# A change to a kernel

A Trainium2 kernel in raw Bass. Each change is traced through the code before it is run; then its result is given, and at the end why.

## The inputs

From the reference program:

~~~python
D_MODEL = 1024
BATCH = 1
SEQ = 256
DEPTH = 2
D_MIX = D_MODEL
HEAD_DIM = 64
A_HEADS = 6
A_DIM = A_HEADS * HEAD_DIM
IDX_HEADS = 4
IDX_DIM = 64
TOPK_MAX = 256
Q_BLOCK = 128
B_HEADS = 6
B_DK = 64
B_DV = 64
B_DIM = B_HEADS * B_DV
HGRN_CHUNK = 64
C_GROUPS = 4
C_DIM = D_MIX - A_DIM - B_DIM
C_GROUP_DIM = C_DIM // C_GROUPS
C_CHUNK = 128
ROPE_THETA = 10000.0
F_DENSE = 2816
N_EXPERTS = 8
TOP_K = 2
F_EXPERT = 3584
N_DENSE = (DEPTH + 1) // 2
N_MOE = DEPTH // 2
EPS = 1e-6
IN_WIDTHS = (A_DIM, HEAD_DIM, HEAD_DIM, IDX_HEADS * IDX_DIM, IDX_DIM, IDX_HEADS, B_HEADS * B_DK, B_HEADS * B_DK, B_HEADS * B_DV, B_HEADS * B_DV, 2 * C_DIM)
IN_DIM = sum(IN_WIDTHS)
N_HEADS = 16
HEAD_DIM_2 = D_MODEL // N_HEADS
HD = N_HEADS * HEAD_DIM_2
ROT_DIM = HEAD_DIM_2 // 4
ROPE_THETA_2 = 500000.0
N_KV_GROUPS = 2
HEADS_PER_GROUP = N_HEADS // N_KV_GROUPS
CMP_LEN = 32
CMP_STRIDE = 16
CMP_HIDDEN = 256
SLC_LEN = 64
SLC_TOPK = 16
WIN = 512
D_FF = 2816
CONV_W = 3
RMS_EPS = 1e-6
def setup_inputs(seed=0):
    out = dict(first_inputs(seed))
    for name, value in second_inputs(seed + 1).items():
        if name != "x":
            out[name + "_2"] = value
    return out
def setup_inputs(seed=0):
    import zlib
    import numpy as np
    out = dict(_drawn_inputs(seed))
    spreads = {}
    factors = {'hgrn_out_norm': 5.776,
     'gmlp_vnorm_g': 6.969,
     'gmlp_vnorm_b': 5.397,
     'gmlp_b_s': 8.0,
     'a_norm_2': 4.771,
     'a_b_f_2': 2.905,
     'a_q_gain_2': 8.0,
     'a_k_gain_2': 7.431,
     'kv_norm_2': 8.0,
     'kc_pe_2': 8.0,
     'vc_pe_2': 62.87,
     'kc_gain_2': 22.422,
     'ks_gain_2': 8.0,
     'kw_gain_2': 8.0,
     'b_norm_2': 8.0,
     'b_b_gate_2': 47.689,
     'b_q_gain_2': 8.0,
     'f_norm_2': 2.732,
     'f_conv_b_2': 5.722}
    for name, (base, spread) in spreads.items():
        noise = np.random.default_rng([zlib.crc32(name.encode()), seed]).standard_normal(out[name].shape)
        drawn = base * np.exp(spread * noise) if base else spread * noise
        out[name] = __import__('jax').numpy.asarray(drawn.astype(out[name].dtype))
    for name, factor in factors.items():
        out[name] = (out[name] * factor).astype(out[name].dtype)
    return out
~~~

## The kernel

This version passes the check below. Parts that the changes do not touch are left out, as marked.

~~~python
from contextlib import ExitStack, contextmanager
import numpy as np
import concourse.bass as bass
from concourse import mybir
F32 = mybir.dt.float32
F32R = mybir.dt.float32r
I32 = mybir.dt.int32
U32 = mybir.dt.uint32
ALU = mybir.AluOpType
ACT = mybir.ActivationFunctionType
AX = mybir.AxisListType
P = 128
D = 1024
KC = D // P
T = 256
TB = T // P
HD = 64
# ... lines 18 to 29 left out
FA_DIM = 3 * D + HEADS2
# ... lines 31 to 34 left out
FG = 512
NT = FG // P
DG = 256
RAW = 6
HI = 4
SLOT = 2048
LEVELS = 7
AQ, AK, AV, IQ, IK, IW, BQ, BF, BI, BG, CU = 0, 384, 448, 512, 768, 832, 836, 1220, 1604, 1988, 2372
C_ID = 0
# ... lines 44 to 85 left out
        self.parts, self.nth, self.first, self.last, self._at = [], [], [], [], []
# ... lines 87 to 113 left out
    def got(self, sem, k=1):
        self.waited[sem] = self.waited.get(sem, 0) + k
        return self._value(self.waited[sem], sem)
    def sent(self, sem, k=1):
        self.signalled[sem] = self.signalled.get(sem, 0) + k
        return self._value(self.signalled[sem], sem)
    @contextmanager
    def loop(self, n, rates):
        before = (dict(self.waited), dict(self.signalled))
# ... lines 123 to 131 left out
def build(nc, a, consts, out):
    with ExitStack() as ctx:
        def semaphore(name):
            return ctx.enter_context(nc.semaphore(name))
# ... lines 136 to 157 left out
        overflow_pass, main_pass = Routed("over"), Routed("main")
        raw_full = [semaphore(f"raw_full{r}") for r in range(RAW)]
# ... lines 160 to 168 stand in the diff
        conv_free = semaphore("conv_free")
        cmp_free = semaphore("cmp_free")
        w_used = semaphore("w_used")
# ... lines 172 to 188 left out
        act_hi = semaphore("act_hi")
# ... lines 190 to 197 stand in the diff
        lb_ln = semaphore("lb_ln")
# ... lines 199 to 225 left out
        lin_evac = semaphore("lin_evac")
        rows_ready = semaphore("rows_ready")
# ... lines 228 to 235 left out
        cond_cols = semaphore("cond_cols")
# ... lines 237 to 257 left out
        dve_step = semaphore("dve_step")
# ... lines 259 to 273 stand in the diff
        ld_ws = semaphore("ld_ws")
        def sb(name, shape, dt=F32):
            return ctx.enter_context(nc.sbuf_tensor(name, shape, dt))
        with nc.sbuf_tensor("raw", [P, RAW, SLOT], F32) as raw:
            pass
        w_lo = sb("w_lo", [P, RAW, SLOT], F32R)
# ... lines 280 to 286 stand in the diff
        X = sb("X", [P, TB, D])
        with nc.sbuf_tensor("Z", [P, TB * FA_DIM], F32) as Zf:
            pass
        Z_lo = sb("Z_lo", [P, TB * FA_DIM], F32R)
        with nc.sbuf_tensor("mix", [P, TB, D], F32) as mix:
# ... lines 292 to 296 left out
        with nc.sbuf_tensor("arena", [P, 11520], F32) as arena:
            pass
        arena_r = sb("arena_r", [P, 11520], F32R)
        ps = ctx.enter_context(nc.psum_tensor("ps", [P, 8, 512], F32))
        ident = const[:, C_ID:C_ID + P]
# ... lines 302 to 305 left out
        H = Zf[:, 2048:4096].rearrange("p (b n) -> p b n", b=TB)
        H_lo = Z_lo[:, 2048:4096].rearrange("p (b n) -> p b n", b=TB)
        gain = Zf[:, 4096:5120]
# ... lines 309 to 319 left out
        sm = Cut(small)
        sumsq = sm(2)
        rstd = sm(2)
# ... lines 323 to 347 left out
        iw_half = sm(8, b=2)
        fa_logf = sm(32, b=2)
# ... lines 350 to 355 stand in the diff
# ... lines 356 to 426 left out
# ... lines 427 to 433 stand in the diff
# ... lines 434 to 481 left out
        def rows(w, c0, nk, f0, nf):
            return w[c0 * P:(c0 + nk) * P, f0:f0 + nf].rearrange("(k p) f -> p k f", p=P)
        def linear_slots(w, n):
            got = []
            for f0 in range(0, n, FG):
                nf = min(FG, n - f0)
                nk = KC if nf <= FG // 2 else KC // 2
                got += [(nk, nf, rows(w, c, nk, f0, nf)) for c in range(0, KC, nk)]
            return got
        block = ctx.enter_context(nc.Block())
# ... lines 492 to 505 stand in the diff
            s["kv"] = linear_slots(a["kv_w_2"], KV_DIM)
# ... lines 507 to 509 left out
            s["nsa_in"] = linear_slots(a["b_w_in_2"][0], NSA_DIM)
            s["nsa_out"] = linear_slots(a["b_w_out_2"][0], D)
# ... lines 512 to 518 stand in the diff
# ... lines 519 to 521 left out
        def gate_slot(g):
            return max(0, 3 * g - 1)
        LEN, BASE = [], {}
        for name in ORDER:
# ... lines 526 to 530 left out
            else:
# ... lines 532 to 541 stand in the diff
            got, sent = counts.got, counts.sent
            n = 0
            def load(src, nk, nf):
                nonlocal n
                r = n % RAW
                if n >= RAW:
                    sp.wait_ge(w_used, n - RAW + 1)
                dst = raw[:, r, 0:nk * nf].rearrange("p (k f) -> p k f", k=nk)
                sp.dma_start(dst, src).then_inc(raw_full[r], 16)
                n += 1
            def dense(wg, wu, wd):
                def down(g):
                    load(rows(wd, 2 * g, 2, 0, D), 2, D)
                for g in range(N_GROUPS):
                    load(rows(wg, 0, KC, g * DG, DG), KC, DG)
                    load(rows(wu, 0, KC, g * DG, DG), KC, DG)
                    if g:
                        down(g - 1)
                down(N_GROUPS - 1)
# ... lines 561 to 605 left out
            sp.dma_start(out[0].rearrange("(b p) n -> p b n", p=P), X[:, :, :]).then_inc(stored, 16)
            sp.wait_ge(stored, 16)
        @block.gpsimd
        def _(pool):
            counts = Counts(pool)
            got, sent = counts.got, counts.sent
            def load(dst, src, sem, **how):
# ... lines 613 to 624 stand in the diff
            load(posi[:, 2:4], a["positions_2"][0].rearrange("(b p) -> p b", p=P), ld_late,
# ... lines 626 to 628 left out
            load(router, a["moe_w_router"][0].rearrange("(c p) e -> p c e", p=P), ld_first)
# ... lines 630 to 658 stand in the diff
                load(dst, a[name][0].partition_broadcast(P), ld_lp)
# ... lines 660 to 679 left out
        def _(act):
# ... lines 681 to 695 left out
            def upto(k):
                while n[0] <= min(k, stop[0] - 1):
                    split()
            def linear(name):
                upto(BASE[name] + len(SL[name]) - 1 + HI - 1)
# ... lines 701 to 745 left out
            def to_columns(first=0, bank=0):
                for k in range(first // 2, 4):
                    c = max(first, 2 * k)
                    act.wait_ge(tr_psum, got(tr_psum))
                    act.activation(xT_hi[:, c:2 * k + 2, :],
                                   ps[:, bank + k, :].rearrange("p (k t) -> p k t", k=2)[:, c - 2 * k:2, :],
                                   ACT.Copy).then_inc(xT_hi_ready, 1)
            def square_sums(src):
                for b in range(TB):
                    act.wait_ge(x_ready, got(x_ready))
                    act.activation(H[:, b, :], src[:, b, :], ACT.Square, accum_out=sumsq[:, b:b + 1]).then_inc(sumsq_ready, 1)
            def root(x, times=1):
                for _ in range(times):
                    act.wait_ge(root_in, got(root_in))
                    act.activation(x, x, ACT.Sqrt).then_inc(root_out, 1)
            def norm(bank=0):
                square_sums(X)
                root(rstd)
                to_columns(bank=bank)
# ... lines 765 to 811 left out
            def dense(name, conv):
                for g in range(N_GROUPS):
# ... lines 814 to 816 left out
                    if conv:
                        act.wait_ge(conv_done, got(conv_done))
                        gate = cgate[:, h:h + 512]
                    else:
# ... lines 821 to 826 stand in the diff
                        act.wait_ge(w_used, BASE[name] + gate_slot(g - 1) + 3)
# ... lines 828 to 835 stand in the diff
# ... lines 836 to 839 left out
            def second_sines():
                act.wait_ge(angles_ready, got(angles_ready))
                for s in (sin2, cos2):
# ... lines 843 to 878 stand in the diff
# ... lines 879 to 893 left out
                if l:
# ... lines 895 to 904 stand in the diff
# ... lines 905 to 911 left out
# ... lines 912 to 924 stand in the diff
                    act.activation(H_hi[:, :, :], H[:, :, :], ACT.Copy).then_inc(rows_high, 1)
# ... lines 926 to 947 left out
# ... lines 948 to 954 stand in the diff
                root(stat_a)
# ... lines 956 to 959 left out
            def conv_layer(name):
                act.wait_ge(conv_tr, got(conv_tr))
                act.activation(convT, ps[:, 7, 0:176], ACT.Copy).then_inc(conv_sb, 1)
# ... lines 963 to 1000 left out
        def _(pe):
# ... lines 1002 to 1010 left out
            def three(out_, lh, ll, rh, rl, start, stop):
# ... lines 1012 to 1018 stand in the diff
                while i < len(slots):
                    nk, nf, _ = slots[i]
                    per = KC // nk
                    if gi >= 2:
                        pe.wait_ge(lin_evac, got(lin_evac))
                    for part in range(per):
# ... lines 1025 to 1037 stand in the diff
                    if gi in between:
                        between[gi]()
# ... lines 1040 to 1062 stand in the diff
            due = []
            def columns(c):
# ... lines 1065 to 1071 stand in the diff
                    for k in range(first // 2, 4):
                        for c in range(max(first, 2 * k), 2 * k + 2):
                            last = pe.transpose(ps[:, bank + k, (c % 2) * T + b * P:(c % 2) * T + (b + 1) * P],
# ... lines 1075 to 1082 stand in the diff
                def transposed(i):
# ... lines 1084 to 1140 left out
                if rows_made is not None:
                    pe.wait_ge(lin_evac, rows_made)
                for k in range(n + 4):
# ... lines 1144 to 1146 left out
                        scores(k)
# ... lines 1148 to 1154 stand in the diff
                        for c in range(KC):
# ... lines 1156 to 1159 left out
                    last.then_inc(w_used, 1)
                def down(g):
# ... lines 1162 to 1171 left out
                    last.then_inc(w_used, 1)
# ... lines 1173 to 1178 stand in the diff
            def experts(to):
                def rows_slot(e, bank, part):
# ... lines 1181 to 1186 left out
                    last.then_inc(w_used, 1)
# ... lines 1188 to 1258 left out
            pe.wait_ge(ld_ident, 16)
            pe.wait_ge(cond_silu, got(cond_silu))
            pe.transpose(ps[:, 7, 0:KC], cond_rows, ident[0:KC, 0:KC]).then_inc(cond_tr, 1)
# ... lines 1262 to 1272 stand in the diff
                    for i, col in enumerate([AQ, AQ + P, AQ + 2 * P, None, IQ, IQ + P, None]):
                        for b in range(TB):
# ... lines 1275 to 1281 stand in the diff
                    for h in range(IDX_HEADS):
                        last = pe.matmul(ps[:, 4 + 2 * b + h % 2, (h // 2) * 256:(h // 2) * 256 + W],
                                         of_head(headsT, h)[:, 4 + h // 2, b * P:(b + 1) * P],
# ... lines 1285 to 1293 stand in the diff
                     [lambda c: z[:, c, AV:AV + HD]], None)
# ... lines 1295 to 1343 left out
                for h in range(B_HEADS):
                    v = [z[:, b, BI + h * HD:BI + (h + 1) * HD] for b in range(TB)]
                    A = [h_A[:, (h % 2 * 6 + h // 2 * TB + b) * P:][:, 0:P] for b in range(TB)]
                    pe.matmul(ps[:, 6, h * HD:(h + 1) * HD], A[0], v[0], start=True, stop=True)
# ... lines 1348 to 1354 stand in the diff
                pe.transpose(ps[:, 1, 0:4], bs_rows, ident[0:4, 0:4]).then_inc(ws_tr, 1)
# ... lines 1356 to 1362 left out
# ... lines 1363 to 1373 stand in the diff
                        for x in (xT_hi, xT_lo):
# ... lines 1375 to 1509 left out
        def _(dve):
# ... lines 1511 to 1523 left out
            def upto(k):
                while n[0] <= min(k, stop[0] - 1):
                    split()
            def step(ins):
                ins.then_inc(dve_step, 1)
                dve.wait_ge(dve_step, sent(dve_step))
            def tt(o, x, y, op):
                step(dve.tensor_tensor(o, x, y, op))
# ... lines 1532 to 1536 left out
            def stt(o, x, s, y, op0, op1):
                step(dve.scalar_tensor_tensor(o, x, s, y, op0, op1))
# ... lines 1539 to 1553 left out
            def to_columns(first=0, bank=0):
                for k in range(first // 2, 4):
                    c = max(first, 2 * k)
                    dve.wait_ge(xT_hi_ready, got(xT_hi_ready))
                    dve.tensor_tensor(xT_lo[:, c:2 * k + 2, :],
                                      ps[:, bank + k, :].rearrange("p (k t) -> p k t", k=2)[:, c - 2 * k:2, :],
                                      xT_hi[:, c:2 * k + 2, :].bitcast(F32), ALU.subtract).then_inc(xT_ready, 1)
# ... lines 1561 to 1568 left out
            def inv_rms():
                dve.wait_ge(sumsq_ready, got(sumsq_ready, 2))
                inv_root(rstd, sumsq, D)
            def gain_loaded():
                gains[0] += 16
                dve.wait_ge(ld_gain, gains[0])
            def scale_with_gain():
                gain_loaded()
                stt(mod[:, 1, :], mod[:, 1, :], 1.0, gain, ALU.add, ALU.mult)
            def norm_rows(adaptive):
                scale = mod[:, 1, :] if adaptive else gain
                for b in range(TB):
                    last = dve.scalar_tensor_tensor(H[:, b, :], X[:, b, :], rstd[:, b:b + 1], scale, ALU.mult, ALU.mult)
                    if adaptive:
                        step(last)
                        last = dve.tensor_tensor(H[:, b, :], H[:, b, :], mod[:, 0, :], ALU.add)
                    last.then_inc(rows_ready, 1)
                    dve.wait_ge(rows_ready, sent(rows_ready))
            def norm():
                inv_rms()
                gain_loaded()
                norm_rows(False)
                to_columns(bank=4)
# ... lines 1592 to 1595 left out
                def evac(gi, bank, f, nf):
                    step(dve.tensor_copy(z[:, 0, f:f + nf], ps[:, bank, 0:nf]))
                    dve.tensor_copy(z[:, 1, f:f + nf], ps[:, bank + 1, 0:nf]).then_inc(lin_evac, 1)
                    dve.wait_ge(lin_evac, sent(lin_evac))
                return evac
            def into_residual(gate):
                def evac(gi, bank, f, nf):
# ... lines 1603 to 1613 left out
# ... lines 1614 to 1657 stand in the diff
                step(dve.tensor_copy(posf[:, 0:2], posi[:, 0:2]))
                for b in range(TB):
                    angles(posf[:, b:b + 1], const[:, C_INV1:C_INV1 + 32], 32, sin1[:, b, :], cos1[:, b, :])
                beat().then_inc(angles_ready, 1)
# ... lines 1662 to 1672 left out
            def beat():
                return dve.tensor_copy(tick[:, 1:2], tick[:, 0:1])
# ... lines 1675 to 1747 left out
            def dense(name, conv):
                for g in range(N_GROUPS):
# ... lines 1750 to 1769 left out
                    else:
                        upto(k + 1 + 2)
# ... lines 1772 to 1785 stand in the diff
                iota = const[:, C_IOTA:C_IOTA + P]
                def product(k):
                    dve.wait_ge(w_used, k + 1)
# ... lines 1789 to 1856 left out
            def add_gated(of):
                for b in range(TB):
                    tt(acc[:, b, :].rearrange("p (k n) -> p k n", k=2), of(b),
                       mod[:, 2, :].rearrange("p (k n) -> p k n", k=2), ALU.mult)
# ... lines 1861 to 1873 stand in the diff
                z = zrows(IN_DIM)
# ... lines 1875 to 2003 left out
                dve.tensor_tensor(V, V, vn_b.unsqueeze(1).to_broadcast([P, TB, C_DIM]), ALU.add).then_inc(v_normed, 1)
                dve.wait_ge(v_normed, sent(v_normed))
                dve.wait_ge(ld_ws, 32 * (l + 1))
                dve.tensor_tensor(ws, ws, const[:, C_M01:C_M01 + P].unsqueeze(1).to_broadcast([P, 4, P]), ALU.mult).then_inc(ws_masked, 1)
                dve.wait_ge(ws_masked, sent(ws_masked))
# ... lines 2009 to 2016 stand in the diff
# ... lines 2017 to 2026 left out
                dve.tensor_tensor(mix[:, :, 2 * BD:D], g_t, z[:, :, CU:CU + C_DIM], ALU.mult).then_inc(rows_ready, 1)
                dve.wait_ge(rows_ready, sent(rows_ready))
                beat().then_inc(lp_free, 1)
                dve.wait_ge(lp_free, sent(lp_free))
                beat().then_inc(gain_free, 1)
                dve.wait_ge(gain_free, sent(gain_free))
# ... lines 2033 to 2057 stand in the diff
                    stop[0] = ROUTED + EARLY_LO
                    dve.wait_ge(rows_high, 1)
                    dve.tensor_tensor(H_lo[:, :, :], H[:, :, :], H_hi[:, :, :].bitcast(F32), ALU.subtract).then_inc(rows_low, 1)
# ... lines 2061 to 2100 left out
                    with dve.Else():
                        for sem, total, more in ((w_lo_ready, ROUTED + EARLY_LO - len(WHOLE), MOE_SLOTS), (dve_step, made, added)):
                            dve.wait_ge(sem, total)
                            dve.sem_inc(sem, more)
# ... lines 2105 to 2110 stand in the diff
            dve.wait_ge(ld_gain, gains[0])
# ... lines 2112 to 2115 left out
            beat().then_inc(gain_free, 1)
# ... lines 2117 to 2318 left out
~~~

## The check

Each version is built for the chip and then run in the instruction-level simulator with its race detector on. The run must end, and the outputs must be finite and agree with the reference within bounds. A version can fail by a data race, a semaphore race, a deadlock, NaN or inf, wrong values, a read of memory that it has not written, or a refusal by the build. The simulator fills memory that was never written with NaN and refuses most reads of bytes that still belong to an earlier tile.

## Change 1, to the kernel above

~~~diff
--- before.py
+++ after.py
@@ -160,9 +160,11 @@
         w_lo_ready = semaphore("w_lo_ready")
         result = semaphore("result")
         gain_free = semaphore("gain_free")
-        bias_taken = semaphore("bias_taken")
-        own_gate_taken = semaphore("own_gate_taken")
-        bias_free = semaphore("bias_free")
+        vec_rows = semaphore("vec_rows")
+        vec_wide = semaphore("vec_wide")
+        vec_made = semaphore("vec_made")
+        vec_clear = semaphore("vec_clear")
+        ld_bias = [semaphore(f"ld_bias{i}") for i in range(2)]
         lp_free = semaphore("lp_free")
         lb_free = semaphore("lb_free")
         ws_free = semaphore("ws_free")
@@ -190,8 +192,6 @@
         angles_ready = semaphore("angles_ready")
         sines = semaphore("sines")
         cond_silu = semaphore("cond_silu")
-        cond_ready = semaphore("cond_ready")
-        cond_hi = semaphore("cond_hi")
         lb_diff = semaphore("lb_diff")
         lb_exp = semaphore("lb_exp")
         lb_sum = semaphore("lb_sum")
@@ -259,15 +259,12 @@
         stored = semaphore("stored")
         ld_first = semaphore("ld_first")
         ld_late = semaphore("ld_late")
-        ada_sums = semaphore("ada_sums")
-        cond_wide_ready = semaphore("cond_wide_ready")
         ld_cond = semaphore("ld_cond")
         ld_ident = semaphore("ld_ident")
         ld_const = semaphore("ld_const")
         ld_conv = semaphore("ld_conv")
         ld_cmp = semaphore("ld_cmp")
         ld_gain = semaphore("ld_gain")
-        ld_mod = semaphore("ld_mod")
         ld_x = semaphore("ld_x")
         ld_lb = semaphore("ld_lb")
         ld_lp = semaphore("ld_lp")
@@ -280,7 +277,7 @@
         w_hi = sb("w_hi", [P, HI, SLOT], F32R)
         xT_hi = sb("xT_hi", [P, KC, T], F32R)
         xT_lo = sb("xT_lo", [P, KC, T], F32R)
-        with nc.sbuf_tensor("cond_wide", [P, KC, P], F32) as cond_wide, nc.sbuf_tensor("gate_sums", [P, D], F32) as gate_sums:
+        with nc.sbuf_tensor("vec", [P, 2, FG], F32) as vec:
             pass
         aT_hi = sb("aT_hi", [P, NT, T], F32R)
         aT_lo = sb("aT_lo", [P, NT, T], F32R)
@@ -350,6 +347,7 @@
         fa_c = sm(32, b=2)
         bsT = sm(4)
         condT = sm(8)
+        two_rows = sm(1)
         ar = Cut(arena)
         mod = ar(3 * D, m=3)
         a1 = ar.at
@@ -427,7 +425,6 @@
         zn = Zf[:, TB * KV_DIM:TB * (KV_DIM + NSA_DIM)].rearrange("p (b n) -> p b n", b=TB)
         gain_n = Zf[:, 5120:6144]
         logits_of = arena[0:N_EXPERTS, 7424:7424 + T]
-        bias_late = arena[:, 8448:8448 + 3 * D]
         blk_hl = [[x[:, 2 * i:2 * i + 2, :].rearrange("p a t -> p (a t)")[:, 0:480] for x in (aT_hi, aT_lo)]
                   for i in range(2)]
         def pairs_of(bank):
@@ -492,14 +489,10 @@
         def linears():
             s = {}
             for l in range(2):
-                for half in range(2):
-                    s[f"ada{l}{half}"] = linear_slots(a["w_ada"][l, :, half * 3 * D:(half + 1) * 3 * D], 3 * D)
+                for v in range(6):
+                    s[f"ada{l}{v}"] = [(2, D, rows(a["w_ada"][l], 2 * q, 2, v * D, D)) for q in range(KC // 2)]
                 s[f"in{l}"] = linear_slots(a["w_in"][l], IN_DIM)
                 s[f"out{l}"] = linear_slots(a["w_out"][l], D)
-                s[f"own{l}"] = s[f"ada{l}0"][8:]
-                s[f"ada{l}0"] = s[f"ada{l}0"][:8]
-                s[f"gate{l}"] = s[f"ada{l}1"][10:]
-                s[f"ada{l}1"] = s[f"ada{l}1"][:10]
             s["fa_in"] = linear_slots(a["a_w_in_2"][0], FA_DIM)
             s["fa_in"] = s["fa_in"][-1:] + s["fa_in"][:-1]
             s["fa_out"] = linear_slots(a["a_w_out_2"][0], D)
@@ -512,7 +505,8 @@
             return s
         SL = linears()
         N_GROUPS = F_DENSE // DG
-        ORDER = ["ada00", "own0", "in0", "ada01", "out0", "gate0", "ffn0", "ada10", "own1", "in1", "ada11", "out1", "gate1", "over", "moe",
+        ORDER = ["ada01", "ada00", "in0", "ada02", "ada04", "ada03", "ada05", "out0", "ada11", "ffn0", "ada10", "in1",
+                 "ada12", "ada14", "ada13", "ada15", "out1", "over", "moe",
                  "fa_in", "fa_out", "conv0", "kv", "nsa_in", "kc", "vc", "nsa_out", "conv1"]
         E_GROUPS = F_EXPERT // FG
         GROUPS = [(e, g) for e in range(N_EXPERTS) for g in range(E_GROUPS)]
@@ -532,10 +526,12 @@
                 LEN += [SLOT] * (3 * N_GROUPS)
         ROUTED = BASE["over"]
         EARLY, EARLY_HI, EARLY_LO = RAW, HI, 2
-        WHOLE = [BASE[name] + i for name in ("own0", "ada01", "gate0", "own1", "ada11", "gate1") for i in range(len(SL[name]))]
-        WHOLE_BANKS = [0, 1, 2, 3, 4, 7]
-        def whole_slot(l, i):
-            return BASE[f"ada{l}1"] + i if i < 10 else BASE[f"gate{l}"] + i - 10
+        VECTORS = [name for name in ORDER if name.startswith("ada")]
+        WHOLE = [BASE[name] + i for name in VECTORS for i in range(len(SL[name]))]
+        VEC_BANK = [0, 1, 0, 1, 0, 4, 5, 0, 0, 1, 0, 4]
+        WIDE_BANK = [4, 2, 2, 2, 2, 6, 4, 2, 2, 2, 2, 6]
+        def vec_used(i):
+            return BASE[VECTORS[i]] + len(SL[VECTORS[i]])
         @block.sync
         def _(sp):
             counts = Counts(sp)
@@ -613,12 +609,17 @@
                 pool.dma_start(dst, src, **how).then_inc(sem, 16)
             load(cond_rows, a["c"][0].rearrange("(k p) -> k p", p=P), ld_cond)
             load(ident, consts[:, C_ID:C_ID + P], ld_ident)
+            def bias_rows(i):
+                l, v = int(VECTORS[i][3]), int(VECTORS[i][4])
+                load(vec[32:P:64, i % 2, :], a["b_ada"][l, v * D:(v + 1) * D].rearrange("(s f) -> s f", s=2), ld_bias[i % 2])
+            pool.wait_ge(vec_clear, 1)
+            bias_rows(0)
+            bias_rows(1)
+            pool.wait_ge(raw_full[1], 16)
+            load(X[:, :, :], a["x"][0].rearrange("(b p) n -> p b n", p=P), ld_x)
             pool.wait_ge(raw_full[3], 16)
-            load(arena[:, 0:3 * D], a["b_ada"][0, 0:3 * D].partition_broadcast(P), ld_mod)
-            load(X[:, :, :], a["x"][0].rearrange("(b p) n -> p b n", p=P), ld_x)
+            load(gain, a["g_norm_mix"][0].partition_broadcast(P), ld_gain)
             pool.wait_ge(raw_full[1], 32)
-            load(gain, a["g_norm_mix"][0].partition_broadcast(P), ld_gain)
-            pool.wait_ge(raw_full[5], 32)
             load(const[:, P:C_END], consts[:, P:C_END], ld_const)
             load(posi[:, 0:2], a["positions"][0].rearrange("(b p) -> p b", p=P), ld_first,
                  allow_slow_non_contiguous=True)
@@ -630,29 +631,29 @@
             def gain_row(src):
                 pool.wait_ge(gain_free, got(gain_free))
                 load(gain, src.partition_broadcast(P), ld_gain)
-            def ada_bias(l, half):
-                if half == 0:
-                    pool.wait_ge(bias_taken, got(bias_taken))
-                else:
-                    pool.wait_ge(bias_free, got(bias_free))
-                load(bias_late, a["b_ada"][l, half * 3 * D:(half + 1) * 3 * D].partition_broadcast(P),
-                     ld_mod)
+            def next_bias(i):
+                pool.wait_ge(vec_wide, i - 1)
+                bias_rows(i)
             for l in range(2):
                 if l:
                     gain_row(a["g_norm_mix"][l])
-                    ada_bias(l, 0)
                     pool.wait_ge(lp_free, got(lp_free))
                 load(onorm, a["hgrn_out_norm"][l].partition_broadcast(P), ld_lp)
                 load(vn_g, a["gmlp_vnorm_g"][l].partition_broadcast(P), ld_lp)
                 load(vn_b, a["gmlp_vnorm_b"][l].partition_broadcast(P), ld_lp)
                 if l:
+                    pool.wait_ge(w_used, BASE["ffn0"] + 3 * N_GROUPS)
+                    next_bias(7)
                     pool.wait_ge(lb_free, got(lb_free))
                     load(lb_rows, a["hgrn_lb_logits"].partition_broadcast(P), ld_lb)
+                for i in range(6 * l + 2, 6 * l + 6):
+                    next_bias(i)
                 pool.wait_ge(ws_free, got(ws_free))
                 load(ws, a["gmlp_w_s"][l].rearrange("g t s -> t g s"), ld_ws)
                 load(bs_rows, a["gmlp_b_s"][l], ld_ws)
-                ada_bias(l, 1)
                 gain_row(a["g_norm_ffn"][l])
+                if l == 0:
+                    next_bias(6)
             gain_row(a["g_final"])
             pool.wait_ge(lp_free, got(lp_free))
             for dst, name in ((qg, "a_q_gain_2"), (kg, "a_k_gain_2"), (bf_b, "a_b_f_2")):
@@ -821,6 +822,8 @@
                         act.wait_ge(w_used, k + 1)
                         gate = ps[:, g % 2 * 2, :]
                     act.activation(act_g[:, h:h + 512], gate, ACT.Silu).then_inc(silu_done, 1)
+                    if name == "ffn0" and g == 0:
+                        vec_over_rows(6)
                     if name == "ffn0" and g == 4:
                         second_sines()
                     if g >= 2:
@@ -828,8 +831,6 @@
                     act.wait_ge(act_prod, got(act_prod))
                     act.activation(aT_hi[:, h // T:h // T + 2, :], act_f[:, h:h + 512].rearrange("p (j t) -> p j t", j=2),
                                    ACT.Copy).then_inc(act_hi, 1)
-                if name == "ffn0":
-                    cond_columns()
                 upto(BASE[name] + 3 * N_GROUPS - 1 + HI - 1)
             def rotary_sines():
                 act.wait_ge(angles_ready, got(angles_ready))
@@ -843,36 +844,34 @@
                     act.activation(s, s, ACT.Sin).then_inc(sines, 1)
                 for s in (sinc, cosc):
                     act.activation(s[0:N_CMP, :], s[0:N_CMP, :], ACT.Sin).then_inc(sines, 1)
-            def cond_columns():
-                act.wait_ge(cond_ready, got(cond_ready))
-                act.activation(xT_hi[:, 0:4, :].rearrange("p a (b m) -> p (a b) m", b=2),
-                                         condT.unsqueeze(2).to_broadcast([P, KC, P]), ACT.Copy).then_inc(cond_hi, 1)
-            def conditioned(name):
-                upto(BASE[name] + 4)
-                act.activation(cond_wide[:, :, :], condT.unsqueeze(2).to_broadcast([P, KC, P]),
-                               ACT.Copy).then_inc(cond_wide_ready, 1)
-                upto(BASE[name] + 6)
+            def vec_row(i):
+                act.wait_ge(w_used, vec_used(i))
+                act.wait_ge(ld_bias[i % 2], 16 * (i // 2 + 1))
+                for s in range(2):
+                    last = act.activation(vec[64 * s:64 * s + 32, i % 2, :], ps[64 * s:64 * s + 32, VEC_BANK[i], :], ACT.Copy)
+                last.then_inc(vec_rows, 1)
+            def vec_over_rows(i):
+                act.wait_ge(vec_wide, i + 1)
+                w = WIDE_BANK[i]
+                v = int(VECTORS[i][4]) % 3
+                act.activation(mod[:, v, :].rearrange("p (k n) -> p k n", k=2), ps[:, w:w + 2, :],
+                               ACT.Copy).then_inc(vec_made, 1)
+            def conditioned(l):
+                if l == 0:
+                    act.wait_ge(vec_clear, 1)
+                    vec_row(0)
                 square_sums(X)
-                upto(BASE[name] + 7)
                 root(rstd)
-                linear(name)
-                upto(BASE["in" + name[3]])
+                vec_row(6 * l + 1)
+                upto(BASE[f"in{l}"])
                 to_columns(bank=4)
-            def whole_sums(l, groups):
-                for g in groups:
-                    act.wait_ge(w_used, whole_slot(l, 2 * g + 1) + 1)
-                    dst = gate_sums[:, 512 * g - 2048:512 * g - 1536] if g >= 4 else arena[:, 512 * g:512 * g + 512]
-                    act.activation(dst, ps[:, WHOLE_BANKS[g], :], ACT.Copy).then_inc(ada_sums, 1)
             def log_of_sigmoid(t):
                 act.wait_ge(lf_abs, got(lf_abs))
                 act.activation(t, t, ACT.Exp, scale=-1.0).then_inc(lf_exp, 1)
                 act.wait_ge(lf_exp, sent(lf_exp))
                 act.activation(t, t, ACT.Ln, bias=ones[:, 0:1]).then_inc(lf_ln, 1)
             for l in range(2):
-                if l == 0:
-                    upto(0)
-                    cond_columns()
-                conditioned(f"ada{l}0")
+                conditioned(l)
                 z = zrows(IN_DIM)
                 base = BASE[f"in{l}"]
                 upto(base + 5)
@@ -895,10 +894,16 @@
                     log_of_sigmoid(h_t1)
                 copy_heads(headsT.rearrange("p n t -> p (n t)"), [(4, 512), (5, 512), (6, 512), (7, 256)], P)
                 act.wait_ge(w_used, base + len(SL[f"in{l}"]))
-                act.wait_ge(lin_evac, 10 + 12 * l)
+                act.wait_ge(lin_evac, 6 + 8 * l)
                 act.activation(z[:, :, BG:BG + BD], z[:, :, BG:BG + BD], ACT.Silu).then_inc(gate_silu, 1)
                 act.activation(z[:, :, CU:CU + 2 * C_DIM], z[:, :, CU:CU + 2 * C_DIM], ACT.Gelu).then_inc(gelu_uv, 1)
-                whole_sums(l, range(4))
+                first = 6 * l + 2
+                vec_row(first)
+                vec_row(first + 1)
+                vec_over_rows(first)
+                vec_row(first + 2)
+                vec_over_rows(first + 1)
+                vec_over_rows(first + 2)
                 attend(dsa[l], att_bufs, att_T, dsa_places)
                 act.wait_ge(rec_tr, got(rec_tr))
                 act.activation(h_QK, ps[:, 5:8, :].rearrange("p k n -> p (k n)"), ACT.Copy).then_inc(rec_cols, 1)
@@ -912,13 +917,18 @@
                 act.activation(wsT.rearrange("p g n -> p (g n)"), ps[:, 0, :], ACT.Copy).then_inc(ws_sb, 1)
                 act.activation(bsT, ps[:, 1, 0:4], ACT.Copy).then_inc(ws_sb, 1)
                 root(stat_a[:, 0:12])
-                whole_sums(l, [4])
+                vec_row(6 * l + 5)
                 upto(BASE[f"out{l}"] + 1)
                 to_columns(3, bank=4)
                 linear(f"out{l}")
-                norm()
-                whole_sums(l, [5])
+                square_sums(X)
+                root(rstd)
+                vec_over_rows(6 * l + 5)
                 if l == 0:
+                    upto(BASE["ffn0"])
+                to_columns()
+                if l == 0:
+                    vec_row(6)
                     dense("ffn0", False)
                 else:
                     stop[0] = ROUTED + EARLY_HI
@@ -948,7 +958,7 @@
             log_of_sigmoid(stat_b)
             for i in range(2):
                 upto(BASE["fa_in"] + 8 + 4 * i)
-                act.wait_ge(lin_evac, 24 + 3 + 2 * i)
+                act.wait_ge(lin_evac, 16 + 3 + 2 * i)
                 x = zrows(FA_DIM)[:, :, i * D:(i + 1) * D]
                 act.activation(head_sq, x, ACT.Square).then_inc(head_squares, 1)
                 upto(BASE["fa_in"] + 10 + 2 * i)
@@ -1012,7 +1022,7 @@
                 pe.matmul(out_, lh, rh, start=start, stop=False)
                 pe.matmul(out_, lh, rl, start=False, stop=False)
                 return pe.matmul(out_, ll, rh, start=False, stop=stop)
-            def linear(name, blocks=TB, cond=False, between={}):
+            def linear(name, blocks=TB, between={}):
                 f = gi = 0
                 slots = SL[name]
                 i = 0
@@ -1025,13 +1035,9 @@
                         hi, lo = slot(nk)
                         for k in range(nk):
                             c = part * nk + k
-                            if not cond:
-                                columns(c)
+                            columns(c)
                             for b in range(blocks):
-                                if cond:
-                                    xh, xl = (x[:, c // 2, c % 2 * P:c % 2 * P + P] for x in (xT_hi, xT_lo))
-                                else:
-                                    xh, xl = (x[:, c, b * P:(b + 1) * P] for x in (xT_hi, xT_lo))
+                                xh, xl = (x[:, c, b * P:(b + 1) * P] for x in (xT_hi, xT_lo))
                                 last = three(ps[:, 2 * (gi % 2) + b, 0:nf], xh, xl, hi[:, k, :], lo[:, k, :],
                                              c == 0, c == KC - 1)
                         last.then_inc(w_used, 1)
@@ -1040,23 +1046,27 @@
                     i += per
                     gi += 1
                 got(lin_evac, min(2, gi))
-            def whole(l, slots):
-                for i in slots:
-                    assert n[0] == whole_slot(l, i)
-                    whole_part(i, WHOLE_BANKS[i // 2])
-            def own_gate(l, slots):
-                for i in slots:
-                    assert n[0] == BASE[f"own{l}"] + i
-                    whole_part(i, 3 - i // 2)
-            def whole_part(i, bank):
+            def vector(i):
+                out_ = ps[:, VEC_BANK[i], :]
+                for q in range(KC // 2):
                     k = n[0]
+                    assert k == BASE[VECTORS[i]] + q
                     pe.wait_ge(raw_full[k % RAW], 16 * (k // RAW + 1))
                     n[0] += 1
-                    for c in range(4):
-                        last = pe.matmul(ps[:, bank, :], cond_wide[:, i % 2 * 4 + c, :],
-                                         raw[:, k % RAW, c * FG:(c + 1) * FG], start=i % 2 == 0 and c == 0,
-                                         stop=i % 2 == 1 and c == 3)
+                    w = raw[:, k % RAW, :].rearrange("p (c s f) -> p c s f", c=2, s=2)
+                    for c in range(2):
+                        for s in range(2):
+                            last = pe.matmul(out_[HD * s:HD * s + HD, :],
+                                             condT[:, 2 * q + c:2 * q + c + 1].to_broadcast([P, HD]), w[:, c, s, :],
+                                             start=q == 0 and c == 0, stop=q == KC // 2 - 1 and c == 1)
                     last.then_inc(w_used, 1)
+            def over_rows(i):
+                pe.wait_ge(vec_rows, i + 1)
+                for s in range(2):
+                    rows_ = slice(HD * s, HD * s + HD)
+                    last = pe.matmul(ps[:, WIDE_BANK[i] + s, :], two_rows[rows_, :].to_broadcast([HD, P]),
+                                     vec[rows_, i % 2, :], start=True, stop=True)
+                last.then_inc(vec_wide, 1)
             def turns(n_, bank):
                 for _ in range(n_):
                     pe.matmul(ps[:, bank, :], ident, const[:, 0:FG], start=True, stop=True)
@@ -1065,7 +1075,7 @@
                 while due and due[0] <= c // 2:
                     pe.wait_ge(xT_ready, got(xT_ready))
                     due.pop(0)
-            def to_columns(src, first=0, bank=0, blocks=True, beside=None):
+            def to_columns(src, first=0, bank=0, blocks=True):
                 for b in range(TB):
                     if b == 0 or blocks:
                         pe.wait_ge(rows_ready, got(rows_ready))
@@ -1075,8 +1085,6 @@
                                                 src[:, b, c * P:(c + 1) * P], ident)
                         if b == TB - 1:
                             last.then_inc(tr_psum, 1)
-                if beside:
-                    beside()
                 assert not due
                 due.extend(range(first // 2, 4))
             def attend(at, bufs, Ts, ops, rows_made=None):
@@ -1148,7 +1156,7 @@
                     if 0 <= k - 4 < n and at.parts[k - 4][0] != "heads":
                         sums(k - 4)
                 pe.wait_ge(att_taken, at.outs(n - 1))
-            def dense():
+            def dense(first=None):
                 def hidden(g, m):
                     hi, lo = slot(KC)
                     for j in range(2):
@@ -1173,6 +1181,8 @@
                 for g in range(N_GROUPS):
                     for m in range(2):
                         hidden(g, m)
+                    if g == 0 and first:
+                        first()
                     if g:
                         down(g - 1)
                 down(N_GROUPS - 1)
@@ -1262,11 +1272,13 @@
             for _ in range(8):
                 pe.matmul(ps[:, 6, 0:P], ident, ident, start=True, stop=True)
             for l in range(2):
-                pe.wait_ge(cond_cols, got(cond_cols))
-                linear(f"ada{l}0", 1, True)
-                pe.wait_ge(cond_wide_ready, l + 1)
-                own_gate(l, range(0, 2))
-                to_columns(H, bank=4, beside=lambda: own_gate(l, range(2, 4)))
+                if l == 0:
+                    pe.wait_ge(cond_cols, got(cond_cols))
+                    vector(0)
+                    over_rows(0)
+                vector(6 * l + 1)
+                over_rows(6 * l + 1)
+                to_columns(H, bank=4)
                 z = zrows(IN_DIM)
                 def head_columns():
                     pe.wait_ge(heads_ready, got(heads_ready))
@@ -1275,7 +1287,7 @@
                             x = k_twice[:, i // 4, b].rearrange("p s d -> p (s d)") if col is None else z[:, b, col:col + P]
                             last = pe.transpose(ps[:, 4 + i // 2, (i % 2) * T + b * P:(i % 2) * T + (b + 1) * P], x, ident)
                     last.then_inc(heads_tr, 1)
-                linear(f"in{l}", between={0: lambda: pe.wait_ge(own_gate_taken, 2 * l + 2), 4: head_columns})
+                linear(f"in{l}", between={4: head_columns})
                 pe.wait_ge(heads_sb, got(heads_sb, 4))
                 for b in range(TB):
                     W = (b + 1) * P
@@ -1285,9 +1297,17 @@
                                          of_head(headsT, h)[:, 6, 0:W], start=True, stop=True)
                     last.then_inc(idx_scores, 1)
                 pe.wait_ge(lin_evac, got(lin_evac, 0))
-                whole(l, range(0, 8))
+                first = 6 * l + 2
+                vector(first)
+                vector(first + 1)
+                over_rows(first)
+                vector(first + 2)
+                pe.wait_ge(vec_made, 5 * l + 1)
+                over_rows(first + 1)
+                pe.wait_ge(vec_made, 5 * l + 2)
+                over_rows(first + 2)
                 pe.wait_ge(idx_taken, got(idx_taken))
-                pe.wait_ge(ada_sums, got(ada_sums, 4))
+                pe.wait_ge(vec_made, 5 * l + 3)
                 attend(dsa[l], att_bufs, att_T, [
                     (lambda h, b=b, hb=hb: of_head(headsT, h)[:, 2 * hb + h // 2, b * P:(b + 1) * P],
                      lambda h, b=b: of_head(headsT, h)[:, 3, 0:(b + 1) * P],
@@ -1348,7 +1368,7 @@
                     pe.matmul(ps[:, 7, h * HD:(h + 1) * HD], h_AX[:, (h % 2 * 3 + h // 2) * P:][:, 0:P], v[0], start=True, stop=False)
                     last = pe.matmul(ps[:, 7, h * HD:(h + 1) * HD], A[1], v[1], start=False, stop=True)
                 last.then_inc(o_out, 1)
-                whole(l, range(8, 10))
+                vector(6 * l + 5)
                 pe.wait_ge(ws_masked, got(ws_masked))
                 for g in range(C_GROUPS):
                     pe.transpose(ps[:, 0, g * P:(g + 1) * P], ws[:, g, :], ident)
@@ -1363,11 +1383,12 @@
                 last.then_inc(spatial, 1)
                 to_columns(mix, 3, bank=4, blocks=False)
                 linear(f"out{l}")
-                whole(l, range(10, 12))
-                got(ada_sums, 2)
+                if l == 0:
+                    vector(6)
+                over_rows(6 * l + 5)
                 to_columns(H)
                 if l == 0:
-                    dense()
+                    dense(lambda: over_rows(6))
                 else:
                     for c in range(KC):
                         columns(c)
@@ -1614,44 +1635,27 @@
                     beat().then_inc(lin_evac, 1)
                     dve.wait_ge(lin_evac, sent(lin_evac))
                 return evac
-            mods = [0]
-            def condition():
-                beat().then_inc(cond_ready, 1)
-                dve.wait_ge(cond_ready, sent(cond_ready))
-                upto(0)
-                dve.wait_ge(cond_hi, got(cond_hi))
-                cb = condT.unsqueeze(2).to_broadcast([P, KC, P])
-                dve.tensor_tensor(xT_lo[:, 0:4, :].rearrange("p a (b m) -> p (a b) m", b=2), cb, xT_hi[:, 0:4, :].rearrange("p a (b m) -> p (a b) m", b=2).bitcast(F32), ALU.subtract).then_inc(cond_cols, 1)
-                dve.wait_ge(cond_cols, sent(cond_cols))
-            def ada(name):
-                flat = arena[:, 0:3 * D]
-                bias = flat if name == "ada00" else bias_late
-                def evac(gi, bank, f, nf):
-                    if gi == 0:
-                        mods[0] += 16
-                        dve.wait_ge(ld_mod, mods[0])
-                    dve.tensor_tensor(flat[:, f:f + nf], bias[:, f:f + nf], ps[:, bank, 0:nf], ALU.add).then_inc(lin_evac, 1)
-                    dve.wait_ge(lin_evac, sent(lin_evac))
-                def rows_in_memory():
+            def normed_for_mixers(l):
+                if l == 0:
                     dve.wait_ge(ld_x, 16)
                     beat().then_inc(x_ready, 2)
                     dve.wait_ge(x_ready, sent(x_ready, 2))
-                def rows_of_norm():
-                    scale_with_gain()
-                    norm_rows(True)
-                between = {2: inv_rms, 3: rows_of_norm}
-                if name == "ada00":
-                    between[1] = rows_in_memory
-                linear(name, evac, between, 0)
-                l = int(name[3])
+                inv_rms()
+                if l == 0:
+                    gain_loaded()
+                    dve.wait_ge(vec_wide, 1)
+                    two = [x.rearrange("p (k n) -> p k n", k=2) for x in (mod[:, 1, :], gain)]
+                    stt(two[0], ps[:, WIDE_BANK[0]:WIDE_BANK[0] + 2, :], 1.0, two[1], ALU.add, ALU.mult)
+                shift = WIDE_BANK[6 * l + 1]
+                for b in range(TB):
+                    stt(H[:, b, :], X[:, b, :], rstd[:, b:b + 1], mod[:, 1, :], ALU.mult, ALU.mult)
+                    h = H[:, b, :].rearrange("p (k n) -> p k n", k=2)
+                    if b == 0:
+                        dve.wait_ge(vec_wide, 6 * l + 2)
+                    dve.tensor_tensor(h, h, ps[:, shift:shift + 2, :], ALU.add).then_inc(rows_ready, 1)
+                    dve.wait_ge(rows_ready, sent(rows_ready))
                 upto(BASE[f"in{l}"])
                 to_columns(bank=4)
-                upto(BASE[f"in{l}"] + 1)
-                for i in range(2):
-                    dve.wait_ge(w_used, BASE[f"own{l}"] + 2 * i + 2)
-                    f = 2 * D + 512 * i
-                    dve.tensor_tensor(flat[:, f:f + 512], bias[:, f:f + 512], ps[:, 3 - i, :], ALU.add).then_inc(own_gate_taken, 1)
-                dve.wait_ge(own_gate_taken, 2 * l + 2)
             def first_angles():
                 dve.wait_ge(ld_const, 16)
                 dve.wait_ge(ld_first, 32)
@@ -1772,14 +1776,14 @@
                         dve.wait_ge(w_used, k + 2)
                     if name == "ffn0" and g == 3:
                         second_angles()
+                    if name == "ffn0" and g == 5:
+                        dve.wait_ge(vec_made, 5)
+                        scale_with_gain()
                     dve.wait_ge(silu_done, got(silu_done))
                     dve.tensor_tensor(act_f[:, cols], act_g[:, cols], up, ALU.mult).then_inc(act_prod, 1)
                     dve.wait_ge(act_hi, got(act_hi))
                     dve.tensor_tensor(aT_lo[:, h // T:h // T + 2, :], act_f[:, cols].rearrange("p (j t) -> p j t", j=2),
                                       aT_hi[:, h // T:h // T + 2, :].bitcast(F32), ALU.subtract).then_inc(act_ready, 1)
-                if name == "ffn0":
-                    dve.wait_ge(w_used, BASE[name] + gate_slot(N_GROUPS - 1) + 2)
-                    condition()
                 upto(BASE[name] + 3 * N_GROUPS - 1 + 2)
                 dve.wait_ge(w_used, BASE[name] + 3 * N_GROUPS)
             def experts(to, base):
@@ -1861,13 +1865,14 @@
                     dve.tensor_tensor(X[:, b, :], X[:, b, :], acc[:, b, :], ALU.add).then_inc(x_ready, 1)
                     dve.wait_ge(x_ready, sent(x_ready))
             step(dve.memset(tick, 0.0))
+            dve.memset(vec[:, :, :], 0.0).then_inc(vec_clear, 1)
+            dve.wait_ge(ld_ident, 16)
+            step(dve.tensor_reduce(two_rows, ident[:, 0:P:32], AX.X, ALU.add))
             dve.wait_ge(cond_tr, got(cond_tr))
-            step(dve.tensor_copy(condT, ps[:, 7, 0:KC]))
+            dve.tensor_copy(condT, ps[:, 7, 0:KC]).then_inc(cond_cols, 1)
             lp_loads = 0
             for l in range(2):
-                if l == 0:
-                    condition()
-                ada(f"ada{l}0")
+                normed_for_mixers(l)
                 if l:
                     beat().then_inc(lb_free, 1)
                     dve.wait_ge(lb_free, sent(lb_free))
@@ -2009,8 +2014,6 @@
                 dve.wait_ge(o_out, got(o_out))
                 for b in range(TB):
                     step(dve.tensor_copy(h_O[:, b, :], ps[:, 6 + b, 0:BD]))
-                beat().then_inc(bias_free, 1)
-                dve.wait_ge(bias_free, sent(bias_free))
                 tt(h_sq, h_O, h_O, ALU.mult)
                 step(dve.tensor_reduce(stat_a[:, 0:12], h_sq.rearrange("p b (h d) -> p (b h) d", d=HD), AX.X, ALU.add))
                 inv_root(stat_a[:, 0:12], stat_a[:, 0:12], HD)
@@ -2033,25 +2036,19 @@
                 upto(BASE[f"out{l}"])
                 to_columns(3, bank=4)
                 def shift_and_scale():
-                    mods[0] += 16
-                    dve.wait_ge(ld_mod, mods[0])
-                    dve.wait_ge(ada_sums, 6 * l + 4)
-                    tt(arena[:, 0:2 * D], arena[:, 0:2 * D], bias_late[:, 0:2 * D], ALU.add)
                     scale_with_gain()
                     if l:
                         step(dve.memset(acc, 0.0))
+                dve.wait_ge(vec_made, 5 * l + 3)
                 linear(f"out{l}", into_residual(True), {0: shift_and_scale})
-                if l == 0:
-                    upto(BASE["ffn0"])
                 inv_rms()
                 norm_rows(True)
                 gain_taken()
+                if l == 0:
+                    upto(BASE["ffn0"])
                 to_columns()
                 if l == 0:
                     upto(BASE["ffn0"] + 1)
-                dve.wait_ge(ada_sums, 6 * l + 6)
-                dve.tensor_tensor(mod[:, 2, :], gate_sums[:, :], bias_late[:, 2 * D:3 * D], ALU.add).then_inc(bias_taken, 1)
-                dve.wait_ge(bias_taken, sent(bias_taken))
                 if l == 0:
                     dense("ffn0", False)
                 else:
@@ -2105,6 +2102,7 @@
                             dve.wait_ge(sem, total + more)
                     stop[0] = len(LEN)
                     experts(main_pass, BASE["moe"])
+                dve.wait_ge(vec_made, 5 * l + 4)
                 add_gated(sums if l == 0 else lambda b: acc[:, b, :].rearrange("p (k n) -> p k n", k=2))
             inv_rms()
             gains[0] += 16
~~~

### Trace

1. Hunks, in order.
- Semaphores: `vec_rows`, `vec_wide`, `vec_made`, `vec_clear` and `ld_bias[0..1]` are added; the bias and cond semaphores and `ld_mod` go.
- `vec` [P, 2, 512] F32 replaces `cond_wide`/`gate_sums` in the block that closes just before `aT_hi`. `two_rows` is added and `bias_late` removed.
- `SL`/`ORDER`: twelve vectors of four slots each, with `VEC_BANK`, `WIDE_BANK` and `vec_used`.
- Pool: bias rows go into `vec` partitions 32 and 96; `next_bias` is new; the load waits move.
- ACT: `vec_row` and `vec_over_rows` are new; the `lin_evac` constants become `6 + 8 * l` and `16 + 3`.
- PE: `vector`, `over_rows` and `dense(first)` are new; `cond` and `beside` are dropped.
- DVE: `normed_for_mixers`, `scale_with_gain` at g = 5, the `vec` memset, the `two_rows` reduce, and `vec_made` waits.

2. Counts. VECTORS is 01, 00, 02, 04, 03, 05, 11, 10, 12, 14, 13, 15, and PE calls `vector` in that order.
- `vec_made`: i = 2, 3, 4, 5, 6 give 1 to 5; i = 8 to 11 give 6 to 9. The waits `5 * l + 1` to `5 * l + 4` and the literal 5 match.
- `lin_evac`: a layer had 4 + 6 + 2 = 12 groups (IN_DIM 2884 makes 6 groups). It now has 8, so 10 + 12l becomes 6 + 8l and 24 becomes 16.
- All of `WHOLE` lies before `ROUTED`, so `len(WHOLE)` still subtracts correctly. The value of `rows_made` is in lines left out.

3. Arithmetic and operands. In `vector`, s = 0 fills partitions 0–63 and s = 1 fills 64–127 of one bank, each with `start` at q = 0, c = 0. Do the two open groups clear each other's bits? The Trainium skill, "PSUM — Partial Sum Buffer", says groups in different quadrants of one bank are independent, so they do not.

`two_rows` sums `ident[:, 0:P:32]`, giving 1 on partitions 0, 32, 64, 96. So `over_rows` adds the product row and the bias row, and weights the rest by 0. Its two row tiles write banks w and w + 1, never the same bank. The final values of `mod` are scale in 1, shift in 0 and gate in 2, by `% 3`. On a step-0 stationary operand and on a DMA partition step of 64, the Trainium skill does not say; both stay open.

4. Start-up. `two_rows` is written under `step` before `cond_cols`, which PE awaits. Pool and ACT both wait `vec_clear`.
- `over_rows(0)` fills banks 4–5, and DVE reads them after `vec_wide` 1.
- `over_rows(1)` fills banks 2–3, read after `vec_wide` 2.
- PE's `to_columns(H, bank=4)` waits both `rows_ready`, which follow those reads, so banks 2–5 are free for the transposes and `in0`.
- Banks 0–1 were released by `vec_rows` 1 and 2.

5. Slot reuse. `next_bias(i)` waits `vec_wide >= i - 1`, meaning `over_rows(i - 2)` has finished with slot i % 2. `vec_row(i)` waits `ld_bias[i % 2]` at 16·(i//2 + 1): 32 for i = 2, 64 for i = 7, 96 for i = 11. That chain orders its overwrite of the slot too. Each `ld_bias` has one DMA in flight.

`vector(4)` reuses bank 0 after `over_rows(2)` waited `vec_rows` 3. Banks 2–3 are reused behind `vec_made`. Can the waits close a cycle? Bias 4 needs `vec_wide` 3, which needs only `vec_row(2)`, so there is none.

6. Around `out0`. `vector(5)` takes bank 4, as `WHOLE_BANKS[4]` did. `to_columns(mix, 3, bank=4)` starts at k = 1, so it uses banks 5–7 only. `vector(6)` (bank 5) and `over_rows(5)` (banks 6–7) follow a linear whose `columns(c)` calls consumed every `xT_ready`. `vec_over_rows(5)` overwrites `mod[:, 2]` after ACT's `x_ready` waits; the body of `into_residual` is left out.

7. Aliasing. `vec` is 2·512·4 = 4096 bytes and is freed at once. `aT_hi` [P, 4, 256] F32R is the next allocation and is also 4096 bytes, so it occupies the same bytes, just as `w_lo` does over `raw`.
- ACT's first `aT_hi` write (g = 0) comes after `vec_over_rows(6)`, which waits `vec_wide` 7, so PE's reads of both slots are done.
- Bias 7 waits `w_used >= BASE["ffn0"] + 33`, the completion of the last `down`.
- `vec_row(7)` waits `vec_used(7)`, four increments later.

The ordering holds. The bank that `down` uses is in lines left out.

8. Ownership of those bytes. `over_rows` reads `vec[rows_, i % 2, :]` with `rows_` = 0:64 and 64:128, which is every partition. Who writes each partition under `vec`?
- 0–31 and 64–95: `vec_row`.
- 32 and 96: `bias_rows`.
- 33–63 and 97–127: only `dve.memset(vec[:, :, :], 0.0)`, once, before the layer loop.

For i = 0 to 6 that memset is still the last writer. Then `dense("ffn0")` runs `act.activation(aT_hi[:, h // T:h // T + 2, :], ...)` on all 128 partitions for g = 0 to 10. Each such write covers 2048 bytes, one whole `vec` slot. The line defining `h` is left out, but any value covers slot 0 or slot 1, and layer 1 reads both: i = 7, 9, 11 read slot 1 and i = 8, 10 read slot 0.

No printed line writes partitions 33–63 or 97–127 of `vec` again, and `vec_clear` is incremented once. So `over_rows(7)`, or `over_rows(8)` at the latest, streams 62 partitions whose last writer was `aT_hi`. The removed `cond_wide` and `gate_sums` were rewritten on all partitions in each layer before being read, so this exposure is new. The zero weights would cancel finite activations, but the matmul still reads those bytes, and they hold another tile's data.

9. Remaining places. In the two layers of the loop, `gain_loaded` is called once per gain load: mix0, ffn0, mix1 (now at g = 5), ffn1. Pool issues the mix1 gain after `next_bias(6)`, which needs only `vec_wide` 5, so it arrives during `ffn0`. `vec_over_rows(6)` writes `mod[:, 1]` after PE consumed the `rows_ready` of `norm_rows`, and DVE waits `vec_made` 5 before scaling it. `condT` lost its `step`, but its only reader is PE, behind `cond_cols`. SBUF use does not grow, since the overlay is freed at once and `two_rows` is cut from `small`.

10. Weighing. The counts, banks and waits in the printed lines close. A build refusal of the broadcast stationary operand or of the stepped DMA would come first, but nothing printed establishes it. A race in the unprinted `down` or `split` code is possible only. The read in step 8 happens on every schedule, at layer 1's `over_rows`, where partitions 33–63 and 97–127 of `vec` last belonged to `aT_hi`. The forecast is that the simulator refuses that read.

Verdict before the run: it reads memory that it has not written, or goes out of bounds (chance of passing: 27 in 100).

### Result

The version read memory that it had not written, or went out of bounds.

~~~text
RuntimeError: Attempt to read data for sbuf tensor vec (id: 11) accessed memory that's potentially conflicting with
  - aT_hi (line 273, 
~~~

## Trying a fix

Step 8 found this: the refused read of `vec` beside `aT_hi` is `over_rows` in layer 1, since `vec_clear` covers a single memset. The message is cut after line 273. The repair must supply `vec` zeros again after `ffn0`, before bias 7.

~~~diff
--- before.py
+++ after.py
@@ -644,4 +644,5 @@
                 if l:
                     pool.wait_ge(w_used, BASE["ffn0"] + 3 * N_GROUPS)
+                    pool.wait_ge(vec_clear, 2)
                     next_bias(7)
                     pool.wait_ge(lb_free, got(lb_free))
@@ -2052,4 +2053,5 @@
                 if l == 0:
                     dense("ffn0", False)
+                    dve.memset(vec[:, :, :], 0.0).then_inc(vec_clear, 1)
                 else:
                     stop[0] = ROUTED + EARLY_LO
~~~

DVE's `dense` ends on `w_used` at the last `down`, so the memset follows every `ffn0` read of `aT_hi`. Pool issues biases 7 and 8 only after `vec_clear` 2, and `vec_row` follows their loads, so nothing fresh is cleared. The second increment follows the first on one engine, and no cycle appears, since DVE needs no bias after bias 6 to finish `dense`, and Pool issues bias 6 before its wait for `vec_clear` 2. The risk left is a second fault in layer 1 that the refusal hid. Chance of passing: 77 in 100.

The patched version passed the check.

The run confirms that zeros written again under `vec` after `ffn0`, with bias 7 held behind `vec_clear` 2, remove the refusal, and that no second fault was hidden; the patched version was not run on a chip. The patch replaces the leftovers with zeros, but their weight in `two_rows` is 0 already. With the finite values that `ffn0` leaves there, the sums are the same with and without it, so it only quiets the check. Pool's wait on `w_used` is now implied by DVE's own wait, so it adds no order.

## Why change 1 failed

The deciding rule is the simulator's, as the check states it: most reads of bytes that still belong to an earlier tile are refused. Before the change, `cond_wide` and `gate_sums` were written whole under their own names in each layer before they were read, which protected these reads.

By the code, `two_rows` is 0 on the partitions that only the memset writes, so finite leftovers add nothing and only the checker objects. A NaN or inf there would spread. Not run on a chip.

The trace in hindsight. Step 8 decided it and holds: it listed the writer of each partition under `vec`. Step 1's list was loose: `cond_silu` and `cond_cols` stay, and `own_gate_taken` and `ada_sums` also go. Step 7 inferred the overlap from allocation order and equal sizes; the message confirms it. Step 8 lacked the line defining `h` but covered both slots; which slot fails first stays unsettled. Steps 2, 6 and 7 rested on left-out lines (`rows_made`, `into_residual`, the bank of `down`). The patched version differs from the failing one only by DVE's second memset and Pool's wait for it, so those doubts, and step 3's broadcast operand and stepped DMA, are closed for the build and the simulator, not for the chip.

To carry over. When a freed SBUF tensor shares bytes with a later one and is used again after the later one was written, list per partition who rewrites it under its own name before each read. To pass this check, padding rows cleared once at start-up and since overwritten through another tensor must be rewritten under their own name or left out of the read, even where their matmul weight is zero.
